# A change to a kernel

A Trainium2 kernel in raw Bass. Each change is traced through the code before it is run; then its result is given, and at the end why.

## The inputs

From the reference program:

~~~python
D_MODEL = 1024
BATCH = 1
SEQ = 512
DEPTH = 2
CHUNK = 64
Q_BLOCK = 128
EPS = 1e-6
NEG_INF = -1e30
MLA_HEADS = 8
QK_NOPE = 64
QK_ROPE = 32
V_HEAD = 64
Q_LORA = 256
KV_LORA = 128
ROPE_THETA = 10000.0
MLA_WIDTH = MLA_HEADS * V_HEAD
POOL_WINDOWS = (2, 4, 8, 16)
POOL_GROUPS = 4
POOL_GROUP_DIM = 64
POOL_WIDTH = POOL_GROUPS * POOL_GROUP_DIM
POOL_MAX_WIN = 16
SGU_BLOCK = 128
SGU_GROUPS = 4
SGU_GROUP_DIM = 64
SGU_WIDTH = SGU_GROUPS * SGU_GROUP_DIM
CONV_K = 3
CONV_WIDTH = 256
N_BRANCH = 4
D_FF = ((8 * D_MODEL + 3 * 256 - 1) // (3 * 256)) * 256
IN_SIZES = (Q_LORA, KV_LORA, QK_ROPE, POOL_WIDTH, SGU_WIDTH, SGU_WIDTH,
            CONV_WIDTH, CONV_WIDTH, CONV_WIDTH, N_BRANCH * D_MODEL)
IN_WIDTH = sum(IN_SIZES)
N_A = DEPTH // 2
N_B = DEPTH - N_A
LEFT_CHUNKS = 8
BAND = (LEFT_CHUNKS + 1) * CHUNK
PAD = LEFT_CHUNKS * CHUNK
D_RNN = D_MODEL
LRU_BLOCKS = 8
LRU_BW = D_RNN // LRU_BLOCKS
CONV_W = 4
LRU_C = 8.0
N_HEADS = 16
HEAD_DIM = D_MODEL // N_HEADS
def setup_inputs(seed=0):
    out = dict(first_inputs(seed))
    for name, value in second_inputs(seed + 1).items():
        if name != "x":
            out[name + "_2"] = value
    return out
def setup_inputs(seed=0):
    import zlib
    import numpy as np
    out = dict(_drawn_inputs(seed))
    spreads = {}
    factors = {'g_cq': 6.738,
     'g_ckv': 4.102,
     'a_norm_2': 4.298,
     'a_conv_b_2': 3.94,
     'a_b_gate_2': 8.0,
     'kv_norm_2': 8.0,
     'k_norm_2': 8.0,
     'b_norm_2': 8.0,
     'b_q_norm_2': 8.0,
     'b_rel_bias_2': 8.0}
    for name, (base, spread) in spreads.items():
        noise = np.random.default_rng([zlib.crc32(name.encode()), seed]).standard_normal(out[name].shape)
        drawn = base * np.exp(spread * noise) if base else spread * noise
        out[name] = __import__('jax').numpy.asarray(drawn.astype(out[name].dtype))
    for name, factor in factors.items():
        out[name] = (out[name] * factor).astype(out[name].dtype)
    return out
~~~

## The kernel

This version passes the check below. Parts that the changes do not touch are left out, as marked.

~~~python
import concourse.bass as bass
from concourse import mybir
from contextlib import ExitStack
F32 = mybir.dt.float32
F32R = mybir.dt.float32r
ALU = mybir.AluOpType
ACT = mybir.ActivationFunctionType
AX = mybir.AxisListType
P = 128
S = 512
D = 1024
DT = D // P
SCORE_AT = ((1, 384), (2, 0), (1, 0), (0, 0))
PROBS = 10 * P
# ... lines 15 to 26 left out
U_IN, U_SLOTS, U_YA, U_OUT = 18, 6 * H1 - 1, DT // 2, DT
U_FFN = 2 * FT + DT * len(CHUNKS)
U_LAYER = U_IN + U_SLOTS + U_YA + U_OUT + U_FFN
QK0, UV1 = 14, 17
N_OUT1, N_PART = 2 + 4 + 9 * H1 - 2 + DT, 1 + 3 * H1 - 1 + U_YA
H2, HD2 = 16, 64
QUARTERS = 4
U_AIN, U_AGATE, U_AOUT = 16, 2, DT
U_MLP = QUARTERS * 2 * DT
U_K, U_V, U_Q, U_O = DT, 8, DT, DT
U_SECOND = U_AIN + U_AGATE + U_AOUT + U_MLP + U_K + U_V + U_Q + U_O + U_MLP
NU = L1 * U_LAYER + U_SECOND
B2 = L1 * U_LAYER
# ... lines 40 to 45 left out
VCOL, NV = {}, 0
# ... lines 47 to 60 left out
SPLIT, SRC, _at, _src = {}, {}, 0, 0
# ... lines 62 to 66 left out
    SPLIT[_n], SRC[_n] = _at, _src
# ... lines 68 to 70 left out
def build(nc, xT, w_all, vecs, cossin, win_fix, pool_w, sgu_wT, sgu_b, sgu_g, bias2, outT):
    base = (nc.sbuf_base + 31) // 32 * 32
    place = [base]
    def at(name, shape, dt, offset):
        return nc.alloc_sbuf_tensor_at(name, shape, dt, offset=offset)
# ... lines 76 to 80 left out
    KB = 1024
    X = at("X", [P, DT, S], F32, room(16 * KB))
    w_hi = at("w_hi", [P, WSLOTS, UNIT], F32R, room(WSLOTS * 4 * KB))
    ow = room(WSLOTS * 4 * KB)
    w_raw = at("w_raw", [P, WSLOTS, UNIT], F32, ow)
    w_lo = at("w_lo", [P, WSLOTS, UNIT], F32R, ow)
    oh = room(32 * KB)
    H_hi = at("H_hi", [P, DT, S], F32R, oh)
    H_lo = at("H_lo", [P, DT, S], F32R, oh + 16 * KB)
    probs2 = at("probs2", [P, 4, PROBS], F32, oh)
    probsT2 = at("probsT2", [P, 2, 3 * S], F32, oh + 4 * (3 * PROBS + 1280))
    o1 = room(32 * KB)
    A = at("A", [P, 16, S], F32, o1)
    Q1 = at("Q1", [P, DT, S], F32, o1)
    K1 = at("K1", [P, DT, S], F32, o1 + 16 * KB)
    Mp = at("Mp", [P, DT, S], F32, o1)
    G0 = at("G0", [P, DT, S], F32, o1 + 16 * KB)
    M_hi = at("M_hi", [P, DT, S], F32R, o1)
    M_lo = at("M_lo", [P, DT, S], F32R, o1 + 16 * KB)
    gelu_g = at("gelu_g", [P, DT, S], F32, o1)
    rec = at("rec", [P, DT, S], F32, o1 + 16 * KB)
# ... lines 102 to 107 stand in the diff
    C_hi = at("C_hi", [P, 3, S], F32R, o3)
    C_lo = at("C_lo", [P, 3, S], F32R, o3 + 6 * KB)
    Z = at("Z", [P, 2, 528], F32, o3 + 12 * KB)
    ZW = 4224
    SA = at("SA", [P, 2, 528], F32, o3 + 12 * KB + ZW)
    SB = at("SB", [P, 2, 528], F32, o3 + 12 * KB + 2 * ZW)
    Zc = at("Zc", [P, 2, 528], F32, o3 + 17 * KB)
    probs = at("probs", [P, 1280], F32, o3 + 12 * KB)
    probsT = at("probsT", [P, 1280], F32, o3 + 17 * KB)
    V1 = at("V1", [P, 4, S], F32, o3 + 22 * KB)
    Qh = at("Qh", [P, S], F32, room(2 * KB))
    Kh = at("Kh", [P, S], F32, room(2 * KB))
# ... lines 120 to 122 left out
    lru_u = at("lru_u", [P, 4, S], F32, o3 + 18 * KB)
    fa = at("fa", [P, 2, S], F32, o3 + 16 * KB)
    fb = at("fb", [P, 2, S], F32, o3 + 20 * KB)
    V2 = at("V2", [P, 4, D], F32, o3)
    rel_bias = at("rel_bias", [P, H2, 2 * P], F32, o3 + 16 * KB)
    RS2 = at("RS2", [P, S], F32, room(2 * KB))
    RS = at("RS", [P, S], F32, room(2 * KB))
    og = room(6 * KB)
    ACC = at("ACC", [P, S], F32, og)
    SQ = at("SQ", [P, 2, S], F32, og + 2 * KB)
    G = at("G", [P, 3, S], F32, og)
    XS = at("XS", [P, 2, S], F32, room(4 * KB))
    V = at("V", [P, NV], F32, room(NV * 4))
    CS = at("CS", [P, S], F32, room(2 * KB))
# ... lines 137 to 146 left out
    hn = at("hn", [P, 4, 8], F32, room(128))
# ... lines 148 to 150 left out
    with ctx:
        ps = ctx.enter_context(nc.psum_tensor("ps", [P, 8, S], F32))
# ... lines 153 to 155 left out
        w_hi_ready, w_lo_ready, w_used, unit_out = sem("w_hi_ready"), sem("w_lo_ready"), sem("w_used"), sem("unit_out")
        w_lo_half = sem("w_lo_half")
        consts_loaded, consts_made = sem("consts_loaded"), sem("consts_made")
        x_loaded = [sem(f"x_loaded{k}") for k in range(DT)]
# ... lines 160 to 169 left out
        chain = sem("chain")
# ... lines 171 to 184 left out
        hn_sq, hn_mm, hn_mean, hn_root, hn_inv, hn_row, hn_turned, hn_done = (
            sem("hn_sq"), sem("hn_mm"), sem("hn_mean"), sem("hn_root"), sem("hn_inv"), sem("hn_row"), sem("hn_turned"), sem("hn_done"))
# ... lines 187 to 189 left out
        def v(name, k=0, n=1):
            return V[:, VCOL[name] + k:VCOL[name] + k + n]
# ... lines 192 to 197 left out
            return (3, 0) if u % 2 == 0 else (2, 1)
        def widths(u):
            return [P * (j + 1) for j in tiles_of(u)]
# ... lines 201 to 207 stand in the diff
            y = t[:, m, :].rearrange("p (q c) -> p q c", c=P)
            return y[:, 0:4:3, :] if u % 2 == 0 else y[:, 1:3, :]
        def scaled2(u):
# ... lines 211 to 217 left out
        def first_units(l):
            u = l * U_LAYER
            return dict(win=u, slots=u + U_IN, ya=u + U_IN + U_SLOTS, out=u + U_IN + U_SLOTS + U_YA,
                        ffn=u + U_IN + U_SLOTS + U_YA + U_OUT)
# ... lines 222 to 236 left out
        UAO = B2 + DT + U_AGATE + DT
# ... lines 238 to 241 left out
        UK = UM0 + U_MLP
        UVV = UK + U_K
        UQ = UVV + U_V
# ... lines 245 to 248 left out
        def _(eng):
            eng.dma_start(V[:], vecs).then_inc(consts_loaded, 16)
            eng.dma_start(w_raw[:, 0, :], w_all[0]).then_inc(w_loaded[0], 16)
            for k in range(DT):
                eng.dma_start(X[:, k, :], xT[k * P:(k + 1) * P, :]).then_inc(x_loaded[k], 16)
# ... lines 254 to 261 left out
            for k in range(DT):
                eng.wait_ge(x_done, XDONE["mlp1"] + k + 1)
                eng.dma_start(outT[k * P:(k + 1) * P, :], X[:, k, :]).then_inc(stored, 16)
            eng.wait_ge(stored, 16 * DT)
        @block.gpsimd
        def _(eng):
# ... lines 268 to 296 left out
            for h in range(H2):
                eng.wait_ge(hi_ready, SPLIT["att2"] + h + 1)
# ... lines 299 to 305 left out
        def _(act):
            def split_weights(u, c):
# ... lines 308 to 310 left out
                nc.scalar.activation(w_hi[:, c % WSLOTS, :], w_raw[:, c % WSLOTS, :], ACT.Copy).then_inc(w_hi_ready, 1)
            def tick(u, c=None):
                split_weights(u + AHEAD, (u if c is None else c) + AHEAD)
            def norm_tile(name, src, ready, k, split, dst):
                n, b, pb, t, on_pe = NORMS[name]
                if ready is x_loaded:
                    act.wait_ge(x_loaded[k], 16)
                else:
                    act.wait_ge(ready[0], ready[1] + k + 1)
                if on_pe:
                    nc.scalar.activation(dst(k), src(k), ACT.Copy, scale=v(name, k)).then_inc(hi_ready, 1)
                    if k >= 2:
                        act.wait_ge(sq_summed, pb // 8 * 7 + k - 1)
                    nc.scalar.activation(SQ[:, k % 2, :], src(k), ACT.Square).then_inc(sqp_ready, 1)
# ... lines 325 to 327 left out
                nc.scalar.activation(SQ[:, (b + k) % 2, :], src(k), ACT.Square).then_inc(sq_ready, 1)
                if split:
                    nc.scalar.activation(dst(k), src(k), ACT.Copy, scale=v(name, k)).then_inc(hi_ready, 1)
            def norm(name, src, ready, d, split=None, dst=None, meanwhile=None, by_token=False, after=None):
                n, b, pb, t, on_pe = NORMS[name]
                for k in range(t):
                    norm_tile(name, src, ready, k, split, dst)
                    if after:
                        after(k)
                norm_root(name, d, meanwhile, by_token)
            def norm_root(name, d, meanwhile=None, by_token=False):
# ... lines 339 to 344 left out
                if by_token:
                    nc.scalar.activation(st[:, 1, 8:12], ps[:, 7, 0:4], ACT.Sqrt, bias=v("eps"), scale=1.0 / d).then_inc(std_ready, 1)
                    return
                nc.scalar.activation(SQ[:, 0 if on_pe else (b + t) % 2, :], ps[:, 7, :], ACT.Sqrt, bias=v("eps"), scale=1.0 / d).then_inc(std_ready, 1)
# ... lines 349 to 356 left out
            def split_src(name, t, dst, src):
                for k in range(t):
                    act.wait_ge(src_ready, SRC[name] + k + 1)
                    nc.scalar.activation(dst(k), src(k), ACT.Copy).then_inc(hi_ready, 1)
# ... lines 361 to 368 left out
            def attention(g0, heads):
                def out_hi(g):
                    h = g - g0
                    act.wait_ge(scaled_done, h + 1)
                    nc.scalar.activation(of_tiles(Y_hi, h // 2, h), scaled2(h), ACT.Copy).then_inc(hi_ready, 1)
                for g in range(g0, g0 + heads):
# ... lines 375 to 381 left out
                    nc.scalar.activation(probsT2[:, h % 2, S:2 * S], ps[:, 5, :], ACT.Copy)
                    nc.scalar.activation(probsT2[:, h % 2, 2 * S:3 * S], ps[:, 6, :], ACT.Copy).then_inc(pt_a, 1)
# ... lines 384 to 388 left out
            def conv_hi(l):
                for k in range(2):
                    act.wait_ge(src_ready, SRC[f"conv{l}"] + k + 1)
                    nc.scalar.activation(Y_hi[:, 8 + k, :], XS[:, k, :], ACT.Copy).then_inc(hi_ready, 1)
            def gate(l, h, b):
                dst = G[:, b - 1, :] if b else G0[:, h, :]
                act.wait_ge(g_lin, l * 4 * DT + 4 * h + (b or 4))
                nc.scalar.activation(dst, dst, ACT.Sigmoid).then_inc(sig_done, 1)
            def slot(l, h):
# ... lines 398 to 407 left out
                for j in range(4):
                    w = P * (j + 1)
                    i = nc.scalar.activation(probs[:, off:off + w], score(j, 0, w), ACT.Exp, bias=st[:, g % 2, j:j + 1],
# ... lines 411 to 419 stand in the diff
                gate(l, h, 3)
                act.wait_ge(t_done, g + 1)
                if g and h % 2 == 0:
                    act.wait_ge(pv_done, g)
                nc.scalar.activation(turned1(h)[:, 0:S], ps[:, 0, :], ACT.Copy)
                nc.scalar.activation(turned1(h)[:, S:S + 384], ps[:, 1, 0:384], ACT.Copy).then_inc(pt_a, 1)
# ... lines 426 to 428 left out
                if h % 2:
                    act.wait_ge(pv_done, g + 1)
                    nc.scalar.activation(Y_hi[:, h // 2, :], ps[:, 3, :], ACT.Copy).then_inc(hi_ready, 1)
                tick(U["g"][0])
            def merge_hi(l, m):
# ... lines 434 to 441 stand in the diff
                if l:
                    act.wait_ge(w_used, U["win"])
                    act.wait_ge(lo_ready, SPLIT[f"conv{l - 1}"] + 2)
                    layer_tables()
                    norm(f"pre_mix{l}", lambda k: X[:, k, :], (x_done, XDONE[f"post_ffn{l - 1}"]), D, True, H_dst,
                         after=lambda k: tick(U["win"] + 1) if k == 3 else None)
                else:
                    split_weights(0, 0)
                    for k in range(DT):
# ... lines 451 to 460 stand in the diff
                norm(f"ckv{l}", lambda k: A[:, 2 + k, :], (unit_out, w0 + 2), 128, meanwhile=lambda: (tick(w0 + 5), tick(w0 + 6)))
                split_src(f"ckv{l}", 1, lambda k: C_hi[:, 2, :], xs(0))
                for u in range(w0 + 7, w0 + 10):
                    tick(u)
                act.wait_ge(br_mm, 3 * l + 1)
                for n in range(4):
                    nc.scalar.activation(SQ[:, 0, 0:256], ps[:, 5 + n // 2, (n % 2) * 256:(n % 2) * 256 + 256], ACT.Square,
                                         accum_out=st[:, 0, 8 + n:9 + n]).then_inc(a_chain, 1)
                    act.wait_ge(a_chain, 5 * l + n + 1)
                nc.scalar.activation(st[:, 1, 8:12], st[:, 0, 8:12], ACT.Sqrt, bias=v("eps"), scale=1.0 / 256).then_inc(a_chain, 1)
                act.wait_ge(a_chain, 5 * l + 5)
                tick(w0 + 10)
                tick(w0 + 11)
                act.wait_ge(br_mm, 3 * l + 2)
                for t in range(2):
                    for q in range(2):
                        r = slice(64 * q, 64 * q + 64)
                        i = nc.scalar.activation(Y_hi[r, 4 + t, :], ps[r, POOL_BANK[2 * t + q], :], ACT.Copy,
                                                 scale=V[r, VCOL[f"pool_scale{l}"] + t:VCOL[f"pool_scale{l}"] + t + 1])
                    i.then_inc(hi_ready, 1)
                for u in range(w0 + 12, w0 + 14):
                    tick(u)
                for k in range(2):
                    act.wait_ge(src_ready, SRC[f"sgu{l}"] + k + 1)
                    nc.scalar.activation(Y_hi[:, 6 + k, :], XS[:, k, :], ACT.Copy).then_inc(hi_ready, 1)
                for u in range(w0 + 14, w0 + U_IN):
                    tick(u)
# ... lines 488 to 497 stand in the diff
                    nc.scalar.activation(hn[:, 0, 0:1], ones[:, 0:1], ACT.Sqrt)
                    norm_root(name, D, by_token=True)
# ... lines 500 to 508 stand in the diff
                def ffn(size, off, u0, i, ticked=0, last=False):
                    for j in range(size):
                        e = off + j + l * FT
                        for q in range(2):
                            if 2 * j + q >= ticked:
                                tick(u0 + 2 * j + q if i is None else i * 24 + (u0 + 2 * j + q), u0 + 2 * j + q)
# ... lines 515 to 517 left out
                        act.wait_ge(src_ready, e + (1 + SRC[f"ffn{l}"] - l * FT))
                        nc.scalar.activation(Y_hi[:, j, :], XS[:, j % 2, :], ACT.Copy).then_inc(hi_ready, 1)
                    for m in range(DT):
                        tick(u0 + 2 * size + m if i is None else i * 24 + (u0 + 2 * size + m), u0 + 2 * size + m)
                        if last and m:
                            post_square(f"post_ffn{l}", U["ffn"] + U_FFN - DT, m - 1)
                ffn(8, 0, U["ffn"], 0, 4)
                ffn(8, 0, U["ffn"], 1)
                if l == 0:
                    act.wait_ge(lru_vec, 1)
                    nc.scalar.activation(sp[:, 8:16], sp[:, 0:8], ACT.Exp).then_inc(lru_act, 1)
# ... lines 529 to 537 stand in the diff
                nc.scalar.activation(Y_hi[:, k, :], rec[:, k, :], ACT.Copy).then_inc(hi_ready, 1)
            def gates(q):
                if q % 2:
                    act.wait_ge(w_used, U_GATE[q // 2] + 1)
                else:
                    act.wait_ge(lru_mm, q // 2 + 1)
                for n in (2 * q, 2 * q + 1):
                    b = 4 + 2 * (n % 2)
                    nc.scalar.activation(lru_r[:, n, :], ps[:, b, :], ACT.Sigmoid, bias=v("a_bg", 2 * n))
                    i = nc.scalar.activation(lru_i[:, n, :], ps[:, b + 1, :], ACT.Sigmoid, bias=v("a_bg", 2 * n + 1))
                i.then_inc(lru_sig, 1)
            def tap(k):
                act.wait_ge(unit_out, U_REC[k] + 1)
                nc.scalar.activation(tapped(k), recp[:, k, 3:515], ACT.Identity, bias=v("a_conv_b", k), scale=v("a_conv", 24 + k)).then_inc(rec_tap, 1)
            def tanh(ns):
                act.wait_ge(lru_sig, max(ns) // 2 + 1)
                for n in ns:
                    nc.scalar.activation(lru_t[:, n, :], lru_r[:, n, :], ACT.Tanh, scale=sp[:, 32 + n:33 + n]).then_inc(lru_tanh, 1)
            def decay(ns):
                act.wait_ge(lru_tanh, max(ns) + 1)
                for n in ns:
                    nc.scalar.activation(lru_r[:, n, :], lru_r[:, n, :], ACT.Exp, scale=sp[:, 24 + n:25 + n]).then_inc(lru_exp, 1)
            def square(ns):
                for n in ns:
                    act.wait_ge(lru_exp, n + 1)
                    nc.scalar.activation(spare(n) if n >= 4 else lru_u[:, n, :], lru_r[:, n, :], ACT.Square).then_inc(lru_sq, 1)
# ... lines 564 to 567 left out
            def gelu(n):
                act.wait_ge(gelu_in, n + 1)
                nc.scalar.activation(gelu_g[:, n, :], gelu_g[:, n, :], ACT.Gelu_apprx_tanh).then_inc(gelu_done, 1)
            def lru_hi(k):
                act.wait_ge(src_ready, SRC["lru"] + k + 1)
                nc.scalar.activation(Y_hi[:, k, :], spare(k), ACT.Copy).then_inc(hi_ready, 1)
            tick(B2 + 2)
            for k in range(3):
                tap(k)
            tick(B2 + 3)
            tick(B2 + 4)
            rec_hi(0)
            rec_hi(1)
            tap(3)
            tick(B2 + 5)
            rec_hi(2)
# ... lines 584 to 593 stand in the diff
            rec_hi(6)
            tick(B2 + 8)
            tick(B2 + 9)
            act.wait_ge(lru_vec, 2)
            tanh((0, 1, 2, 3))
            tap(7)
            decay((0, 1, 2, 3))
            tick(B2 + 10)
            rec_hi(7)
            square((0, 1, 2, 3))
            gates(2)
            tick(B2 + 11)
            sqrt((0, 1, 2, 3))
            tick(B2 + 12)
            gates(3)
            tanh((4, 5, 6, 7))
            tick(B2 + 13)
            decay((4, 5, 6, 7))
            tick(B2 + 14)
            square((4, 5, 6, 7))
            tick(B2 + 15)
            sqrt((4, 5, 6, 7))
            tick(B2 + 16)
            for n in range(5):
                gelu(n)
            tick(B2 + 17)
# ... lines 620 to 632 stand in the diff
                x_tile("mlp0", "a_out")(k - 1)
            def mlp(n, U0):
                x_tile(f"mlp{n}", "b_out" if n else "a_out")(DT - 1)
                tick(U0)
                norm_root(f"mlp{n}", D)
                def quarter(i, first, last):
                    for j in range(8):
# ... lines 640 to 645 left out
                        nc.scalar.activation(Y_hi[:, j, :], XS[:, j % 2, :], ACT.Copy).then_inc(hi_ready, 1)
# ... lines 647 to 654 left out
                quarter(QUARTERS - 1, False, True)
            mlp(0, UM0)
            act.dma_start(rel_bias[:], bias2).then_inc(bias_loaded, 16)
# ... lines 658 to 669 stand in the diff
            def head_row(i):
                act.wait_ge(hn_inv, i + 1)
                if i:
                    act.wait_ge(hn_turned, i)
                nc.scalar.activation(XS[:, 0, :].rearrange("p (n d) -> p n d", d=HD2), hn[:, 2, :, None].to_broadcast([P, 8, HD2]), ACT.Copy).then_inc(hn_row, 1)
            act.wait_ge(sq_added, NORMS["mlp1"][1])
            for t in range(8):
                if t:
# ... lines 678 to 684 stand in the diff
            for u in range(UVV + 1, UVV + 8):
                tick(u)
                if u >= UVV + 5:
                    for k in range(2 * (u - UVV - 5), 2 * (u - UVV - 5) + 2):
                        act.wait_ge(w_used, u)
                        nc.scalar.activation(H_hi[:, k, :], X[:, k, :], ACT.Copy, scale=v("b_norm", k)).then_inc(hi_ready, 1)
            act.wait_ge(w_used, UVV + 8)
            for k in (6, 7):
                nc.scalar.activation(H_hi[:, k, :], X[:, k, :], ACT.Copy, scale=v("b_norm", k)).then_inc(hi_ready, 1)
            for t in range(8):
                tick(UQ + t)
# ... lines 696 to 702 stand in the diff
                exps(2 * H1 + h)
            attention(2 * H1, H2)
            for k in range(DT):
# ... lines 706 to 711 left out
        def _(pe):
# ... lines 713 to 717 left out
            def unit(u, c, out, xh, xl, tiles, free, ready=None, squares=None, step=1, made=lo_ready):
                pe.wait_ge(w_lo_ready, u + 1)
                if free is not None:
                    pe.wait_ge(unit_out, free)
                s = c % WSLOTS
                for k in range(tiles):
                    if squares:
                        squares(k)
                    if ready is not None:
                        pe.wait_ge(made, ready + (step * (k + 1)))
                    m = three(out, w_hi[:, s, k * P:(k + 1) * P], w_lo[:, s, k * P:(k + 1) * P], xh(k), xl(k), k == 0, k == tiles - 1)
# ... lines 729 to 735 stand in the diff
                def tile(k):
                    pe.wait_ge(lo_ready, ready + k + 1)
                for k in range(wide):
                    tile(k)
# ... lines 740 to 745 stand in the diff
                    if squares:
                        squares(k)
                for u in range(u0, u0 + n):
                    for k in range(wide, DT):
                        if u == u0:
                            tile(k)
                        m = product(u, k)
                        if u == u0 and squares:
                            squares(k)
                    m.then_inc(w_used, 1)
            Hh, Hl = (lambda k: H_hi[:, k, :]), (lambda k: H_lo[:, k, :])
            Yh, Yl = (lambda k: Y_hi[:, k, :]), (lambda k: Y_lo[:, k, :])
            Mh, Ml = (lambda k: M_hi[:, k, :]), (lambda k: M_lo[:, k, :])
            def gemm(u0, n, xh, xl, tiles=8):
                for u in range(u0, u0 + n):
                    unit(u, u, ps[:, u % 4, :], xh, xl, tiles, u - 3 if u >= 4 else None)
            def square_sum(name):
                n, b, pb, t, on_pe = NORMS[name]
                def one(k):
# ... lines 765 to 767 left out
                    MM(ps[:, 7, :], ones[:], SQ[:, k % 2, :], start=k == 0, stop=k == t - 1).then_inc(sq_summed if k < t - 1 else ssum_ready, 1)
                return one
            def norm(name):
                n, b, pb, t, on_pe = NORMS[name]
                if on_pe:
                    for k in range(t):
                        square_sum(name)(k)
                    return
                pe.wait_ge(sq_added, b + t)
                if n:
                    pe.wait_ge(std_ready, n)
                MM(ps[:, 7, :], ones[:], ACC[:], start=True, stop=True).then_inc(ssum_ready, 1)
# ... lines 780 to 805 left out
            def scores(u):
                m, w = u // 2, widths(u)
                if u % 2 == 0:
                    pe.wait_ge(hn_done, 8 + m + 1)
                if u:
                    pe.wait_ge(s_free, u)
# ... lines 812 to 819 stand in the diff
                n = 0
                for e in range(2):
                    for i in range(4):
# ... lines 823 to 872 left out
            def slot(l, h):
# ... lines 874 to 879 left out
                else:
                    pe.wait_ge(unit_out, first_units(l)["slots"] - 1)
# ... lines 882 to 893 left out
                if h == 0:
                    pe.wait_ge(lo_ready, SPLIT[f"conv{l}"] + 2)
# ... lines 896 to 904 left out
                if h % 2:
                    pe.wait_ge(pt_a, g + 1)
                    pe.wait_ge(pt_v, g + 1)
                    if h > 1:
                        pe.wait_ge(lo_ready, SPLIT[f"att{l}"] + h // 2)
                    values(h - 1)
                gate(0)
            def attended(l):
                for q in range(U_YA):
                    u = first_units(l)["ya"] + q
                    pe.wait_ge(w_lo_ready, u + 1)
                    for e in range(2):
                        o = YA0 + 2 * q + e
                        freed(l, o)
                        for k in range(4):
                            if q == 0 and e == 0:
                                pe.wait_ge(lo_ready, SPLIT[f"att{l}"] + k + 1)
# ... lines 922 to 925 left out
            for l in range(L1):
                U = first_units(l)
                w0 = U["win"]
                if l:
                    together(w0, 3, Hh, Hl, SPLIT[f"pre_mix{l}"], square_sum(f"pre_mix{l}"))
# ... lines 931 to 939 stand in the diff
                gemm(w0 + 7, 3, Hh, Hl)
                pe.wait_ge(unit_out, w0 + 8)
                for n in range(4):
# ... lines 943 to 946 left out
                gemm(w0 + 10, 2, Hh, Hl)
# ... lines 948 to 954 left out
                gemm(w0 + 12, 1, Hh, Hl)
# ... lines 956 to 961 left out
                gemm(w0 + 13, 1, Hh, Hl)
                pe.wait_ge(lo_ready, SPLIT[f"pool{l}"] + 2)
                project(l, w0 + QK0, 0)
                gemm(w0 + a_unit(14), 2, Hh, Hl)
                u = w0 + UV1
# ... lines 967 to 983 left out
                def ffn(size, u0, i, e, first=0):
# ... lines 985 to 998 left out
            def gelu_unit(n):
                if n < 4:
                    pe.wait_ge(unit_out, U_REC[4 + (n - B2) % 4] + 1)
# ... lines 1002 to 1004 left out
            def gates(q):
                u = U_GATE[q // 2]
                pe.wait_ge(w_lo_ready, u + 1)
                if q:
                    pe.wait_ge(lru_sig, q)
                else:
                    pe.wait_ge(std_ready, NORMS["a_norm"][0] + 1)
                    pe.wait_ge(src_ready, SRC["rec"] + 4)
                for n in (2 * q, 2 * q + 1):
                    pe.wait_ge(lo_ready, SPLIT["rec"] + n + 1)
                    for e in range(2):
                        c0 = (2 * (n % 4) + e) * P
                        m = three(ps[:, 4 + 2 * (n % 2) + e, :], w_hi[:, u % 4, c0:c0 + P], w_lo[:, u % 4, c0:c0 + P], Y_hi[:, n, :], Y_lo[:, n, :], True, True)
                m.then_inc(w_used if q % 2 else lru_mm, 1)
# ... lines 1019 to 1046 left out
            def head_sums(i):
                pe.wait_ge(hn_sq, i + 1)
# ... lines 1049 to 1062 left out
            def between(i, at=4):
                def one(k):
                    if k == at:
                        if i % 8 >= 2:
                            head_turn(i - 2)
                        if i % 8:
                            head_sums(i - 1)
                return one
# ... lines 1071 to 1077 left out
            for t in range(1, 8):
                if t >= 4:
                    pe.wait_ge(hn_sq, t - 3)
                unit(UK + t, UK + t, ps[:, t % 4, :], Hh, Hl, 8, UK + t - 3 if t < 4 else None, squares=between(t))
            for half in range(2):
                for q in range(4):
                    u = UVV + 4 * half + q
                    pe.wait_ge(w_lo_ready, u + 1)
                    if q == 0:
                        if half == 0:
                            pe.wait_ge(hn_sq, 6)
# ... lines 1089 to 1103 left out
                            MM(o, H_hi[:, 2 * q + k, t], wl, start=False, stop=False)
                            m = MM(o, H_lo[:, 2 * q + k, t], wh, start=False, stop=last)
                    m.then_inc(w_used, 1)
# ... lines 1107 to 1124 stand in the diff
            gemm(UO + 1, DT - 1, Yh, Yl)
            mlp(1, UM1)
        @block.vector
        def _(dve):
# ... lines 1129 to 1145 left out
            def out_of(u):
                dve.sem_inc(unit_out, 1)
            def add_squares(name, k):
                n, b, pb, t, on_pe = NORMS[name]
                dve.wait_ge(sq_ready, b + k + 1)
                if k == 0:
                    i = VE.tensor_copy(ACC[:], SQ[:, (b + k) % 2, :])
# ... lines 1153 to 1160 left out
            def lo_gain(split, k, src, gain, hi, lo):
                dve.wait_ge(hi_ready, SPLIT[split] + k + 1)
                VE.scalar_tensor_tensor(lo, src, gain, f(hi), ALU.mult, ALU.subtract).then_inc(lo_ready, 1)
                dve.wait_ge(lo_ready, SPLIT[split] + k + 1)
# ... lines 1165 to 1172 left out
            def post_norm(p, name, then, split):
# ... lines 1174 to 1180 left out
                for k in range(DT):
                    VE.tensor_tensor(X[:, k, :], X[:, k, :], XS[:, k % 2, :], ALU.add).then_inc(x_done, 1)
# ... lines 1183 to 1187 left out
            def scaled_out(u, dst):
                dve.wait_ge(w_used, u + 1)
                VE.tensor_tensor(dst, ps[:, u % 4, :], RS[:], ALU.mult).then_inc(unit_out, 1)
                dve.wait_ge(unit_out, u + 1)
            def copy_out(u, dst):
                dve.wait_ge(w_used, u + 1)
                VE.tensor_copy(dst, ps[:, u % 4, :]).then_inc(unit_out, 1)
                dve.wait_ge(unit_out, u + 1)
            def moved(h):
                g = 2 * H1 + h
                dve.wait_ge(s_ready, g + 1)
                if h >= 4:
                    dve.wait_ge(t_done, g - 3)
                w, hs = widths(h), slice(2 * (h // 2), 2 * (h // 2) + 2)
                link(VE.tensor_copy(kept_pair(h, 0)[:, :, 0:w[0] - 2 * P], ps[:, 0:2, S - w[0]:2 * P]))
                link(VE.scalar_tensor_tensor(kept_pair(h, 0)[:, :, w[0] - 2 * P:w[0]], ps[:, 0:2, 2 * P:S], 1.0, rel_bias[:, hs, :], ALU.mult, ALU.add))
                VE.scalar_tensor_tensor(kept_pair(h, 1), ps[:, 2:4, S - w[1]:S], 1.0, rel_bias[:, hs, 2 * P - w[1]:2 * P], ALU.mult, ALU.add).then_inc(s_free, 1)
                dve.wait_ge(s_free, h + 1)
            def maxima(h):
                g = 2 * H1 + h
                for s in range(2):
                    link(VE.tensor_reduce(st[:, g % 2, 8 + 2 * s:10 + 2 * s], kept_pair(h, s), AX.X, ALU.max))
                VE.tensor_scalar(st[:, g % 2, 0:4], st[:, g % 2, 8:12], -1.0, None, ALU.mult).then_inc(max_ready, 1)
                dve.wait_ge(max_ready, g + 1)
# ... lines 1212 to 1218 left out
            def attention(heads):
                def scaled(h):
                    dve.wait_ge(pv_done, 2 * H1 + h + 1)
                    if h >= 2:
                        dve.wait_ge(lo_ready, SPLIT["att2"] + h - 1)
# ... lines 1224 to 1247 left out
            def freed(last=False):
                dve.sem_inc(out_free, 1)
                if last:
                    dve.sem_inc(unit_out, 1)
# ... lines 1252 to 1261 left out
            def gate(l, h, b):
                u, o = slot_units(l, h)["g"][b], slot_outs(h)["g"][b]
                dst = G[:, b - 1, :] if b else G0[:, h, :]
                dve.wait_ge(w_used, u + 1)
                VE.tensor_tensor(dst, ps[:, bank(o), :], RS[:], ALU.mult).then_inc(g_lin, 1)
# ... lines 1267 to 1332 left out
            def lo_of(split, k, dst, src, hi):
                dve.wait_ge(hi_ready, SPLIT[split] + k + 1)
                VE.tensor_tensor(dst, src, f(hi), ALU.subtract).then_inc(lo_ready, 1)
                dve.wait_ge(lo_ready, SPLIT[split] + k + 1)
            dve.wait_ge(consts_loaded, 16)
            for l in range(L1):
                U = first_units(l)
                w0 = U["win"]
# ... lines 1341 to 1393 left out
                for t in range(2):
                    dve.wait_ge(hi_ready, SPLIT[f"pool{l}"] + t + 1)
# ... lines 1396 to 1402 left out
                    dve.wait_ge(lo_ready, SPLIT[f"pool{l}"] + t + 1)
# ... lines 1404 to 1416 left out
                dve.wait_ge(w_used, w0 + UV1 + 1)
# ... lines 1418 to 1431 left out
                def ffn(size, u0, i, off, lk, last=False):
# ... lines 1433 to 1435 left out
                    for j in range(size):
                        dve.wait_ge(w_used, at_(u0 + 2 * j + 1))
                        VE.tensor_tensor(fa[:, j % 2, :], ps[:, (u0 + 2 * j) % 4, :], RS[:], ALU.mult).then_inc(f_lin, 1)
                        dve.wait_ge(f_lin, e_(l * FT + off + j + 1))
                        dve.sem_inc(unit_out, 1)
                        dve.wait_ge(w_used, at_(u0 + 2 * j + 2))
                        dve.wait_ge(f_act, e_(l * FT + off + j + 1))
                        lk(VE.tensor_tensor(XS[:, j % 2, :], fb[:, j % 2, :], ps[:, (u0 + 2 * j + 1) % 4, :], ALU.mult))
                        dve.sem_inc(unit_out, 1)
                        VE.tensor_tensor(XS[:, j % 2, :], XS[:, j % 2, :], RS[:], ALU.mult).then_inc(src_ready, 1)
                        k0 = SPLIT[f"ffn{l}"] + off + j + 1
                        dve.wait_ge(src_ready, e_(SRC[f"ffn{l}"] + off + j + 1))
# ... lines 1448 to 1450 left out
                    for m in range(8):
                        c = u0 + 2 * size + m
                        dve.wait_ge(w_used, at_(c + 1))
                        if i == 0:
                            VE.tensor_copy(Dn[:, m, :], ps[:, c % 4, :]).then_inc(unit_out, 1)
                        else:
                            VE.tensor_tensor(Dn[:, m, :], Dn[:, m, :], ps[:, c % 4, :], ALU.add).then_inc(unit_out, 1)
                        dve.wait_ge(unit_out, at_(c + 1))
# ... lines 1459 to 1477 left out
            def rec_out(k):
                dve.wait_ge(w_used, U_REC[k] + 1)
                VE.tensor_tensor(recp[:, k, 3:515], ps[:, (B2 + k) % 4, :], RS[:], ALU.mult).then_inc(unit_out, 1)
                dve.wait_ge(unit_out, U_REC[k] + 1)
                if k == 6:
                    dve.sem_inc(unit_out, 1)
# ... lines 1484 to 1491 left out
            def gelu_out(n):
                dve.wait_ge(w_used, U_GELU[n] + 1)
                VE.tensor_tensor(gelu_g[:, n, :], ps[:, n % 4, :], RS[:], ALU.mult).then_inc(gelu_in, 1)
                dve.wait_ge(gelu_in, n + 1)
                dve.sem_inc(unit_out, 1)
                if n == 1:
                    dve.sem_inc(unit_out, 1)
# ... lines 1499 to 1506 left out
            def recur(n):
                dve.wait_ge(lru_root, n + 1)
                drive = spare(n) if n >= 4 else lru_i[:, n, :]
                link(VE.tensor_tensor(drive, lru_i[:, n, :], root_of(n), ALU.mult))
                link(VE.tensor_tensor_scan(lru_t[:, n, :], lru_r[:, n, :], drive, 0.0, ALU.mult, ALU.add))
            def product(n):
                dve.wait_ge(gelu_done, n + 1)
                VE.tensor_tensor(spare(n), lru_t[:, n, :], gelu_g[:, n, :], ALU.mult).then_inc(src_ready, 1)
                dve.wait_ge(src_ready, SRC["lru"] + n + 1)
                if n:
                    lru_lo(n - 1)
# ... lines 1518 to 1520 left out
            for k in range(3):
                rec_out(k)
            conv(0)
            conv(1)
            rec_out(3)
            rec_lo(0)
            conv(2)
            rec_lo(1)
# ... lines 1529 to 1541 stand in the diff
            rec_out(7)
            rec_lo(6)
            conv(7)
            gelu_out(0)
# ... lines 1546 to 1548 left out
            gelu_out(1)
            gated(2)
            for n in range(4):
                recur(n)
            gelu_out(2)
            gated(3)
            gelu_out(3)
            for n in range(4, 8):
# ... lines 1557 to 1576 stand in the diff
                VE.tensor_tensor(X[:, k, :], X[:, k, :], ps[:, u % 4, :], ALU.add).then_inc(x_done, 1)
                dve.wait_ge(x_done, XDONE[name] + k + 1)
                dve.sem_inc(unit_out, 1)
            for k in range(8):
                add_to_x(UAO + k, k, "a_out")
                add_squares("mlp0", k)
                x_lo("mlp_in0", "mlp0", k)
            def mlp(n, U0):
                link(root(f"mlp{n}", RS[:]))
                def ups(i, lk):
                    for j in range(8):
                        dve.wait_ge(f_act, i * 8 + (L1 * FT + n * 32 + j + 1))
                        dve.sem_inc(unit_out, 1)
                        k0 = SPLIT[f"mlp{n}"] + j + 1
# ... lines 1591 to 1596 left out
                def body(i, lk):
                    ups(i, lk)
                    for m in range(8):
                        c = U0 + 8 + m
                        dve.wait_ge(w_used, i * 16 + (c + 1))
                        VE.tensor_tensor(X[:, m, :], X[:, m, :], ps[:, c % 4, :], ALU.add).then_inc(unit_out, 1)
                        dve.wait_ge(unit_out, i * 16 + (c + 1))
# ... lines 1604 to 1620 left out
            def head_mean(i):
                dve.wait_ge(hn_mm, i + 1)
                VE.scalar_tensor_tensor(hn[:, 0, :], ps[:, 7, 0:8], 1.0 / HD2, hn[:, 3, :], ALU.mult, ALU.add).then_inc(hn_mean, 1)
                dve.wait_ge(hn_mean, i + 1)
            def head_inverse(i):
# ... lines 1626 to 1628 left out
                VE.reciprocal(hn[:, 2, :], hn[:, 1, :]).then_inc(hn_inv, 1)
                dve.wait_ge(hn_inv, i + 1)
            def head_scaled(i, dst, gain):
                dve.wait_ge(hn_turned, i + 1)
                VE.scalar_tensor_tensor(dst, dst, v(gain), ps[:, 6, :], ALU.mult, ALU.mult).then_inc(hn_done, 1)
                dve.wait_ge(hn_done, i + 1)
                dve.sem_inc(unit_out, 1)
            def head(i):
                if i >= 8:
                    head_scaled(i, Q1[:, i - 8, :], "q_norm")
                else:
                    head_scaled(i, K1[:, i, :], "k_norm")
            for t in range(1, 8):
                if t >= 2:
                    head(t - 2)
                head_mean(t - 1)
                head_inverse(t - 1)
            head(6)
            head_mean(7)
            head_inverse(7)
            head(7)
# ... lines 1650 to 1655 left out
            def v_out(half):
                for q in range(3):
                    dve.sem_inc(unit_out, 1)
                for i_ in range(4):
                    link(VE.tensor_scalar(V2[:, i_, half * S:(half + 1) * S], ps[:, V_BANK[half][i_], :], st[:, 0, 8 + i_:9 + i_], None, ALU.mult))
                dve.sem_inc(unit_out, 1)
            dve.wait_ge(w_used, UVV + 4)
            v_out(0)
            for k in range(8):
                x_lo("b_norm", "b_norm", k)
            dve.wait_ge(w_used, UVV + 8)
            v_out(1)
            for t in range(1, 8):
                if t >= 2:
# ... lines 1670 to 1686 stand in the diff
                add_squares("mlp1", k)
                x_lo("mlp_in1", "mlp1", k)
            mlp(1, UM1)
def lay_out(inp):
# ... lines 1691 to 1697 left out
    def unit(parts):
        u = np.zeros((P, UNIT), np.float32)
        at = 0
        for b in parts:
            u[:, at:at + b.shape[1]] = b
            at += b.shape[1]
        units.append(u)
# ... lines 1705 to 1707 left out
    for l in range(L1):
        w = inp["w_in"][l]
        unit(column(w, cols(0))), unit(column(w, cols(P))), unit(column(w, cols(256))), unit(column(w, kr))
        def head(h):
            c = h * QK + np.r_[0:96, 80:96, 64:80]
            unit(column(inp["w_uq"][l], c, range(2)) + [inp["w_ukv"][l][:, cols(h * P)]])
# ... lines 1714 to 1788 left out
    for half in range(2):
        for t in range(2):
            win = (2, 4, 8, 16)[2 * t + half]
# ... lines 1792 to 1811 left out
~~~

## The check

Each version is built for the chip and then run in the instruction-level simulator with its race detector on. The run must end, and the outputs must be finite and agree with the reference within bounds. A version can fail by a data race, a semaphore race, a deadlock, NaN or inf, wrong values, a read of memory that it has not written, or a refusal by the build. The simulator fills memory that was never written with NaN and refuses most reads of bytes that still belong to an earlier tile.

## Change 1, to the kernel above

~~~diff
--- before.py
+++ after.py
@@ -102,6 +102,8 @@
     oy = room(40 * KB)
     Y_hi = at("Y_hi", [P, 10, S], F32R, oy)
     Y_lo = at("Y_lo", [P, 10, S], F32R, oy + 20 * KB)
+    early = at("early", [P, 2, PROBS], F32, oy + 8 * KB)
+    early2 = at("early2", [P, PROBS], F32, oy + 28 * KB)
     lru_r = at("lru_r", [P, DT, S], F32, oy)
     lru_i = at("lru_i", [P, DT, S], F32, oy + 20 * KB)
     o3 = room(30 * KB)
@@ -201,7 +203,8 @@
         def kept(u, s, e0, n=1):
             w = widths(u)
             c = (2 * w[0] if s else 0) + e0 * w[s]
-            return probs2[:, u % 4, c:c + n * w[s]]
+            t = early[:, u, :] if u < 2 else early2 if u == 2 else probs2[:, u % 4, :]
+            return t[:, c:c + n * w[s]]
         def kept_pair(u, s):
             return kept(u, s, 0, 2).rearrange("p (e c) -> p e c", e=2)
         def of_tiles(t, m, u):
@@ -411,9 +414,9 @@
                                              scale=QK ** -0.5, accum_out=st[:, g % 2, 4 + j:5 + j])
                     off += w
                 i.then_inc(exp_done, 1)
+                tick(U["g"][2])
                 if h == 0:
                     conv_hi(l)
-                tick(U["g"][2])
                 gate(l, h, 1)
                 tick(U["g"][3])
                 gate(l, h, 2)
@@ -434,8 +437,10 @@
                 act.wait_ge(merged, l * DT + m + 1)
                 nc.scalar.activation(M_hi[:, m, :], XS[:, m % 2, :], ACT.Copy).then_inc(merged_hi, 1)
             act.wait_ge(consts_loaded, 16)
+            nc.scalar.activation(hn[:, 0, 0:1], v("eps"), ACT.Copy)
             for l in range(L1):
                 U = first_units(l)
+                w0 = U["win"]
                 def layer_tables():
                     for dst, src in ((poolw, pool_w), (sguw, sgu_wT), (sgub, sgu_b), (sgug, sgu_g)):
                         act.dma_start(dst[:], src[l]).then_inc(layer_loaded, 16)
@@ -451,10 +456,9 @@
                         act.wait_ge(x_loaded[k], 16)
                         nc.scalar.activation(H_hi[:, k, :], X[:, k, :], ACT.Copy, scale=v("pre_mix0", k)).then_inc(hi_ready, 1)
                     split_weights(1, 1)
-                    norm("pre_mix0", lambda k: X[:, k, :], x_loaded, D, meanwhile=layer_tables,
+                    norm("pre_mix0", lambda k: X[:, k, :], x_loaded, D, meanwhile=lambda: (tick(w0 + 1), tick(w0 + 2), layer_tables()),
                          after=lambda k: tick(U["win"]) if k == 3 else None)
-                w0 = U["win"]
-                for u in range(w0 + 2 if l else w0 + 1, w0 + 4):
+                for u in range(w0 + 2 if l else w0 + 3, w0 + 4):
                     tick(u)
                 norm(f"cq{l}", lambda k: A[:, k, :], (unit_out, w0), 256, True, lambda k: C_hi[:, k, :], lambda: tick(w0 + 4))
                 act.wait_ge(cq_root, l + 1)
@@ -488,10 +492,11 @@
                 for h in range(H1):
                     slot(l, h)
                 gate(l, H1 - 1, 0)
-                for m, u in enumerate((U["ya"], U["ya"] + 1, U["ya"] + 2, None, U["ya"] + 3, None, U["out"], None)):
+                for m, u in enumerate((U["ya"], U["ya"] + 1, U["ya"] + 2, None, U["ya"] + 3, None, None, None)):
                     if u is not None:
                         tick(u)
                     merge_hi(l, m)
+                tick(U["out"])
                 def post_square(name, u0, k):
                     norm_tile(name, lambda k: Dn[:, k, :], (unit_out, u0), k, None, None)
                 def post_root(name):
@@ -500,9 +505,9 @@
                 for k in range(1, U_OUT):
                     tick(U["out"] + k)
                     post_square(f"post_mix{l}", U["out"], k - 1)
-                tick(U["ffn"])
                 norm_tile(f"post_mix{l}", lambda k: ps[:, (U["out"] + k) % 4, :], (w_used, U["out"]), DT - 1, None, None)
                 post_root(f"post_mix{l}")
+                tick(U["ffn"])
                 norm(f"pre_ffn{l}", lambda k: X[:, k, :], (x_done, XDONE[f"post_mix{l}"]), D, True, H_dst, after=lambda k: tick(U["ffn"] + 1) if k == 3 else None)
                 tick(U["ffn"] + 2)
                 tick(U["ffn"] + 3)
@@ -529,9 +534,9 @@
                     act.wait_ge(lru_act, 1)
                     nc.scalar.activation(sp[:, 16:24], sp[:, 8:16], ACT.Ln, bias=1.0).then_inc(lru_act, 1)
                 ffn(6, 16, U["ffn"] + 48, None, 0, True)
-                tick((l + 1) * U_LAYER)
                 post_square(f"post_ffn{l}", U["ffn"] + U_FFN - DT, DT - 1)
                 post_root(f"post_ffn{l}")
+                tick((l + 1) * U_LAYER)
             norm("a_norm", lambda k: X[:, k, :], (x_done, XDONE["post_ffn1"]), D, True, H_dst, after=lambda k: tick(B2 + 1) if k == 3 else None)
             def rec_hi(k):
                 act.wait_ge(src_ready, SRC["rec"] + k + 1)
@@ -584,10 +589,10 @@
             tap(4)
             tick(B2 + 6)
             rec_hi(3)
+            tap(5)
+            gates(0)
+            tick(B2 + 7)
             rec_hi(4)
-            gates(0)
-            tap(5)
-            tick(B2 + 7)
             rec_hi(5)
             tap(6)
             gates(1)
@@ -620,13 +625,11 @@
             lru_hi(0)
             gelu(5)
             lru_hi(1)
+            gelu(6)
+            tick(UAO)
             lru_hi(2)
-            tick(UAO)
-            gelu(6)
-            lru_hi(3)
-            lru_hi(4)
             gelu(7)
-            for k in (5, 6, 7):
+            for k in range(3, DT):
                 lru_hi(k)
             for k in range(1, DT):
                 tick(UAO + k)
@@ -658,12 +661,12 @@
             x_tile("kv_norm", "mlp0")(DT - 1)
             tick(UK)
             norm_root("kv_norm", D, by_token=True)
-            def head_raw(i, u, dst, scale):
+            def head_raw(i, u, b, dst, scale):
                 act.wait_ge(w_used, u + 1)
                 if i >= 2:
                     act.wait_ge(hn_mm, i - 1)
-                nc.scalar.activation(SQ[:, i % 2, :], ps[:, u % 4, :], ACT.Square)
-                nc.scalar.activation(dst, ps[:, u % 4, :], ACT.Copy, scale=scale).then_inc(hn_sq, 1)
+                nc.scalar.activation(SQ[:, i % 2, :], ps[:, b, :], ACT.Square)
+                nc.scalar.activation(dst, ps[:, b, :], ACT.Copy, scale=scale).then_inc(hn_sq, 1)
             def head_root(i):
                 act.wait_ge(hn_mean, i + 1)
                 nc.scalar.activation(hn[:, 1, :], hn[:, 0, :], ACT.Sqrt).then_inc(hn_root, 1)
@@ -678,7 +681,7 @@
                     tick(UK + t)
                     head_root(t - 1)
                     head_row(t - 1)
-                head_raw(t, UK + t, K1[:, t, :], 1.0)
+                head_raw(t, UK + t, (UK + t) % 4, K1[:, t, :], 1.0)
             tick(UVV)
             head_root(7)
             head_row(7)
@@ -696,7 +699,7 @@
                 if t:
                     head_root(8 + t - 1)
                     head_row(8 + t - 1)
-                head_raw(8 + t, UQ + t, Q1[:, t, :], HD2 ** -0.5)
+                head_raw(8 + t, UQ + t, 4 + t % 2, Q1[:, t, :], HD2 ** -0.5)
             head_root(15)
             head_row(15)
             for h in range(3):
@@ -729,7 +732,7 @@
                 m.then_inc(w_used, 1)
             def together(u0, n, xh, xl, ready, squares, wide=5, late=0):
                 pe.wait_ge(w_lo_ready, u0 + n - (1 if late else 0))
-                pe.wait_ge(unit_out, u0 + n - 4)
+                pe.wait_ge(unit_out, u0 + n - 4 - (1 if late else 0))
                 def product(u, k):
                     s = u % WSLOTS
                     return three(ps[:, s, :], w_hi[:, s, k * P:(k + 1) * P], w_lo[:, s, k * P:(k + 1) * P], xh(k), xl(k), k == 0, k == DT - 1)
@@ -740,6 +743,7 @@
                     for u in range(u0, u0 + n - (1 if k < late else 0)):
                         if late and k == late and u == u0 + n - 1:
                             pe.wait_ge(w_lo_ready, u0 + n)
+                            pe.wait_ge(unit_out, u0 + n - 4)
                             for q in range(late):
                                 product(u, q)
                         product(u, k)
@@ -812,8 +816,6 @@
                 for s, j in enumerate(tiles_of(u)):
                     for e in range(2):
                         r = slice(64 * e, 64 * e + 64)
-                        if u == 0 and s == 1 and e == 1:
-                            pe.wait_ge(hn_sq, 16)
                         i = MM(ps[:, 2 * s + e, S - w[s]:S], Q1[r, m, j * P:(j + 1) * P], K1[r, m, 0:w[s]], start=True, stop=True)
                 i.then_inc(s_ready, 1)
             def turn_pair(u):
@@ -931,9 +933,9 @@
                     gemm(w0 + 3, 2, Hh, Hl)
                 else:
                     unit(w0, w0, ps[:, w0 % 4, :], Hh, Hl, 8, None, SPLIT[f"pre_mix{l}"])
-                    gemm(w0 + 1, 1, Hh, Hl)
+                    gemm(w0 + 1, 2, Hh, Hl)
                     norm("pre_mix0")
-                    gemm(w0 + 2, 3, Hh, Hl)
+                    gemm(w0 + 3, 2, Hh, Hl)
                 norm(f"cq{l}")
                 gemm(w0 + 5, 2, Hh, Hl)
                 norm(f"ckv{l}")
@@ -1107,18 +1109,17 @@
             for t in range(8):
                 if t == 0:
                     pe.wait_ge(unit_out, UVV + 4)
-                elif t == 1:
+                elif t >= 2:
+                    pe.wait_ge(hn_sq, 8 + t - 1)
+                unit(UQ + t, UQ + t, ps[:, 4 + t % 2, :], Hh, Hl, 8, None, SPLIT["b_norm"] if t == 0 else None, squares=between(8 + t))
+                if t == 3:
                     pe.wait_ge(unit_out, UVV + 8)
-                elif t >= 4:
-                    pe.wait_ge(hn_sq, 8 + t - 3)
-                unit(UQ + t, UQ + t, ps[:, t % 4, :], Hh, Hl, 8, None, SPLIT["b_norm"] if t == 0 else None, squares=between(8 + t))
+                if 3 <= t < 6:
+                    scores(t - 3)
             head_turn(14)
-            pe.wait_ge(hn_sq, 15)
-            scores(0)
+            pe.wait_ge(hn_sq, 16)
             head_sums(15)
-            scores(1)
             head_turn(15)
-            scores(2)
             pe.wait_ge(hn_done, 16)
             attention(2 * H1, H2)
             unit(UO, UO, ps[:, UO % 4, :], Yh, Yl, 8, UO - 3, SPLIT["att2"], step=2)
@@ -1529,13 +1530,13 @@
             rec_out(4)
             conv(3)
             rec_lo(2)
+            rec_out(5)
             conv(4)
-            rec_out(5)
             rec_lo(3)
             conv(5)
             rec_lo(4)
+            rec_out(6)
             gated(0)
-            rec_out(6)
             rec_lo(5)
             conv(6)
             gated(1)
@@ -1557,20 +1558,17 @@
                 spread(n)
             gelu_out(4)
             recur(4)
-            product(0)
             recur(5)
             gelu_out(5)
+            product(0)
+            recur(6)
             product(1)
-            recur(6)
+            gelu_out(6)
+            recur(7)
             product(2)
-            recur(7)
-            gelu_out(6)
-            product(3)
-            product(4)
-            product(5)
             gelu_out(7)
-            product(6)
-            product(7)
+            for n in range(3, DT):
+                product(n)
             lru_lo(7)
             def add_to_x(u, k, name):
                 dve.wait_ge(w_used, u + 1)
@@ -1670,17 +1668,14 @@
                     head(8 + t - 2)
                 head_mean(8 + t - 1)
                 head_inverse(8 + t - 1)
+                if 4 <= t < 7:
+                    moved(t - 4)
+                    maxima(t - 4)
             head(14)
-            moved(0)
             head_mean(15)
             head_inverse(15)
-            maxima(0)
-            moved(1)
-            maxima(1)
+            head(15)
             inverse(0)
-            head(15)
-            moved(2)
-            maxima(2)
             attention(H2)
             for k in range(8):
                 add_to_x(UO + k, k, "b_out")
~~~

### Trace

1. The diff, hunk by hunk.
- `early`, `early2` alias the Y region.
- `kept` sends u=0,1 to `early`, u=2 to `early2`.
- First-layer slot: `tick(U["g"][2])` goes before `conv_hi`.
- An added Copy writes `hn[:, 0, 0:1]`; `w0` is set earlier.
- pre_mix0: two ticks join `meanwhile`; the loop starts at `w0 + 3`.
- Ticks of out, ffn and the next layer move later.
- rec: `tap(5)`, `gates(0)`, `tick(B2 + 7)` precede `rec_hi(4)`.
- gelu/lru_hi order changes on ACT.
- `head_raw` takes a bank; Q uses `4 + t % 2`.
- `together` splits its `unit_out` wait.
- `scores` loses `hn_sq, 16`.
- First-layer gemms are grouped 2 and 2 around the norm.
- The PE Q loop changes banks and waits, and issues scores(0..2) inside.
- DVE: `rec_out(5)`, `rec_out(6)` move earlier; recur/product/gelu_out are reordered; `moved`/`maxima` enter the Q loop.

2. Early buffers. PROBS = 1280, so a row is 5120 bytes. `early` spans oy+8192 to oy+18432, that is Y_hi tiles 4 to 8. `early2` spans oy+28672 to oy+33792, Y_lo tiles 4 to the middle of 6. Could attention output overwrite them? `out_hi(h)` writes tile h // 2, so tile 4 first comes at h=8, long after pairs 0 to 2 have been turned and `scaled_done` reaches 9. Earlier readers of Y are the mlp0 matmuls, which PE completes in order before `s_ready`. The separate place is needed because probs2 lies over H_hi/H_lo, which the Q units still read.

3. The added Copy reads `v("eps")` after `consts_loaded`, and an SBUF operand is legal on ScalarE. Its target is rewritten by ACT and then `head_mean` before `head_root` reads it.

4. First layer. `gemm(w0 + 1, 2)` covers units 1 and 2 in banks 1 and 2, both u < 4, never used before. The ticks `w0 + 1` and `w0 + 2` now come ahead of the root. AHEAD is not printed. The total of ticks is unchanged: w0, w0+1, w0+2, then w0+3.

5. `together` with late: the first wait becomes `u0 + n - 5`, enough for the first n-1 units. Before the last unit's first product stands `pe.wait_ge(unit_out, u0 + n - 4)`. Its bank is therefore freed before use.

6. rec order. `tap(5)` waits for `rec_out(5)`, which DVE now reaches after `rec_lo(2)`; that needs `rec_hi(2)`, already issued. `gates(0)` needs conv(3), before it on DVE. `rec_out(6)` ahead of `gated(0)` removes a dependency. No cycle shows.

7. lru order. ACT: lru_hi(0), gelu(5), lru_hi(1), gelu(6), tick, lru_hi(2), gelu(7). DVE: gelu_out(5), product(0), product(1) (with lru_lo(0)), gelu_out(6), product(2) (with lru_lo(1)), gelu_out(7). gelu(6) needs gelu_out(6), which needs lru_hi(0); gelu(7) needs lru_hi(1) through product(2). Both come earlier on ACT. `spare` is left out.

8. Scores against DVE. After t=3, `scores(0)` waits `hn_done` 9: head(8) is run by DVE in trip t=2, fed by head_turn(8) in PE unit t=2. After t=4, `scores(1)` waits `s_free` 1. DVE reaches `moved(0)` in trip 4 after head(10) and head_mean(11), fed by unit t=4, ahead of scores(1). scores(2) needs `hn_done` 10 and `s_free` 2, moved(1) in trip 5. No deadlock. `maxima(0)` writes `st[:, 0, 8:12]`, after v_out(1) on the same engine.

9. Reuse of Q banks. At t=2, `hn_sq` 9 says that head_raw(8) has read bank 4; at t=7, `hn_sq` 14 covers index 13, t=5, bank 5. Scores use banks 0 to 3, so the removed `hn_sq, 16` is not needed for them.

10. The removed `elif t == 1: pe.wait_ge(unit_out, UVV + 8)`. It stood before unit t=1 and so also before what `squares=between(9)` issues there: 9 % 8 = 1, so `head_sums(8)` runs at k=4. Its result is read from `ps[:, 7, 0:8]`, so it writes bank 7. The replacement wait comes only after unit t=3. Is bank 7 still holding V then?

11. V_BANK is left out, so its contents come by inference. Each half keeps four banks open, one per token tile. Half 0 starts with `hn_sq` 6, meaning K tiles 4 and 5 (banks 0 and 1) are free while banks 2 and 3 may hold tiles 6 and 7; banks 6 and 7 serve the remaining head work. This points to 0, 1, 4, 5. The old Q unit 0 wrote bank 0 after only `UVV + 4`, so half 1 cannot hold bank 0. Four banks out of 1 to 7 must include one of 4 to 7. Bank 4 or 5 would collide with the new Q unit 0 or 1; bank 7 with head_sums(8). Only 1, 2, 3, 6 would escape. Disjoint halves give 2, 3, 6, 7, and they also explain why the old wait stood at t=1 rather than at t=2, where bank 2 is first used.

12. Does any other line order head_sums(8) after v_out(1)? Its printed wait is `hn_sq` 9, from ACT after `w_used` UQ+1. Unit UQ itself waits for `lo_ready` of b_norm up to tile 8, and DVE runs those x_lo before v_out(1). `unit_out` UVV+4 is v_out(0). A `hn_mean` wait for index 7, if one stands in the left-out lines, would be met before v_out(0). Nothing printed reaches past v_out(1).

13. v_out(1) reads its four banks one after another through `link`, each a full 512 columns, while PE may write bank 7. The Trainium skill's PSUM page says that two engines on one bank and quadrant at once collide, and asks for a semaphore guard by bank. head_turn(8) in bank 6 is safe: it follows hn_row(8), hence head_inverse(8), which DVE issues after v_out(1).

14. Weighing. Deadlocks and buffer lifetimes close. The one open access is head_sums(8) into bank 7 without `UVV + 8`, or the Q units in banks 4 and 5 under another layout. The likely first failure is an unordered PSUM access; stale values would be its consequence. The doubt is the unseen V_BANK.

Verdict before the run: it fails with a data race (chance of passing: 30 in 100).

### Result

The version failed with a data race.

~~~text
PsumBankConflict: PSUM bank conflict (core 0): PE WRITE(ps) and the earlier DVE READ(ps) both use PSUM bank 7, partitions 0-31, and nothing orders them: the earlier instruction is DVE instruction #1300 and engine PE is only synchronized with DVE instructions through #1296.
Prior Instruction I-18792 : DVE TensorScalarPtr wait:S[chain]>=536 out=[dt.float32@V2_89_set+3584:[[4096, 128], [1, 512]]] in=[dt.float32@ps_set+3584:[[4096, 128], [1, 512]], dt.float32@st_107_set+11:[[32, 128], [1, 1]]] op0=AluOpType.mult reverse0=False op1=AluOpType.bypass reverse1=False apply_transpose=False is_tensor_scalar_addr=False is_scalar_tensor_tensor=False is_tensor_tensor_scan=False negate_second_output=False  update:S[chain]++1
Current Instruction I-13008 :  PE Matmult wait:S[hn_mean]>=8 out=[dt.float32@ps_set+3584:[[4096, 128], [1, 2]]] in=[dt.float32@ones64_101_set:[[128, 128], [64, 2]], dt.float32@SQ_94_set:[[1024, 128], [1, 128]]] start_tensor_calc=True stop_tensor_calc=True tile_size=(128, 128) tile_position=(0, 0) 
~~~

## Trying a fix

Steps 10 to 13: `head_sums(8)` (PE, `hn_mean` 8) overtakes `v_out(1)`'s bank-7 read (DVE #1300, offset 3584); `UVV + 8` must return to t=1. Same slip, untraced: `maxima(2)` left its place after `inverse(0)` and overwrites the `st[:, 0, 0:4]` of `maxima(0)` before `exps(16)`.

~~~diff
--- before.py
+++ after.py
@@ -1110,9 +1110,9 @@
                 if t == 0:
                     pe.wait_ge(unit_out, UVV + 4)
-                elif t >= 2:
+                elif t == 1:
+                    pe.wait_ge(unit_out, UVV + 8)
+                else:
                     pe.wait_ge(hn_sq, 8 + t - 1)
                 unit(UQ + t, UQ + t, ps[:, 4 + t % 2, :], Hh, Hl, 8, None, SPLIT["b_norm"] if t == 0 else None, squares=between(8 + t))
-                if t == 3:
-                    pe.wait_ge(unit_out, UVV + 8)
                 if 3 <= t < 6:
                     scores(t - 3)
@@ -1671,5 +1671,6 @@
                 if 4 <= t < 7:
                     moved(t - 4)
-                    maxima(t - 4)
+                    if t < 6:
+                        maxima(t - 4)
             head(14)
             head_mean(15)
@@ -1677,4 +1678,5 @@
             head(15)
             inverse(0)
+            maxima(2)
             attention(H2)
             for k in range(8):
~~~

The `unit_out` wait puts all of `v_out(1)` before `head_sums(8)`, and every later scores write too. `moved(2)` stays in trip 6, so `s_free` keeps its order. `maxima(2)` follows `inverse(0)` again, which likely waits for the first exponentials; these need only `maxima(0)`, so no cycle arises. No count changes. The remaining doubt is the left-out attention code, where earlier scores or the new buffers could meet a missing wait. Chance of passing: 82 in 100.

The patched version passed the check.

The run confirms that the patched version passes; it was not run on a chip. The patch cures the fault. It gives up starting unit t=1 before `UVV + 8`, and `maxima(2)` inside the Q loop; banks 4 and 5 and the early scores stay. The wait could also stand directly before `head_sums(8)`, provided that half 1 does not hold bank 5, which unit t=1 writes before that call; `V_BANK` is left out, and no run tried this place. No run tested the `maxima(2)` hunk alone; its reason rests on the left-out bodies of `exps` and `inverse`.

## Why change 1 failed

The Trainium skill's PSUM page gives the deciding rule: accesses of two engines to one bank and quadrant must be ordered, even at different columns. Before the change, the wait for `UVV + 8` ahead of unit t=1 supplied that order, because DVE raises the count after its four reads. By that page a chip gives collision errors and wrong data; a matmul that lands first also overwrites V.

The second fault has its own rule, which no run tested alone: columns of a half of `st` may be refilled only after the last reader of those columns. `inverse(0)`, which likely waits for the first exponentials, stood before `maxima(2)` and supplied that.

The trace in hindsight. The forecast of the trace was right. Step 10 found the removed wait, and step 12 found that nothing printed takes its place. Step 14 is false where it says that buffer lifetimes close and that one access is open, and step 8 looked only at `maxima(0)`. Units 0 and 2 share a half of `st`, since g is 16 and 18. ACT reaches the first `exps` only after `head_row(15)`, which waits for `head_inverse(15)`, later on DVE than trip 6. The body of that `exps` is left out, so its read is inferred, and the message does not report this fault.

Step 11 inferred the left-out `V_BANK`; the message settles that token tile 3 of half 1 reads bank 7, but the other entries stay unseen. Step 12 guessed a left-out `hn_mean` wait for index 7, and the message confirms it. The alternative in step 14, a collision of Q units in banks 4 and 5, was not what the simulator reported. The patched version keeps those banks, and its wait for `UVV + 8` follows unit t=0, so half 1 is unlikely to hold bank 4.

To carry over. When a wait is moved past a matmul unit because its output banks changed, list every PSUM write issued inside that unit through callbacks such as `squares=between(...)`, and check that each bank is still guarded against its pending readers. When producers are moved ahead of their consumers, check too that a two-slot buffer such as `st[:, g % 2, ...]` is not filled a third time before its first slot has been read.
